# A change to a kernel

A Trainium2 kernel in Tile for eight cores. Each change is traced through the code before it is run; then its result is given, and at the end why.

## The inputs

From the reference program:

~~~python
D_MODEL = 1024
BATCH = 1
SEQ = 256
DEPTH = 2
FOX_HEADS = 8
FOX_HEAD_DIM = 64
FOX_W = FOX_HEADS * FOX_HEAD_DIM
FORGET_BIAS_MEAN = 3.0
FORGET_W_SCALE = 0.1
RET_HEADS = 8
RET_QK_DIM = 64
RET_V_DIM = 128
RET_QK_W = RET_HEADS * RET_QK_DIM
RET_V_W = RET_HEADS * RET_V_DIM
RET_CHUNK = 128
MLA_HEADS = 8
MLA_Q_RANK = 384
MLA_KV_RANK = 256
MLA_NOPE_DIM = 64
MLA_ROPE_DIM = 32
MLA_V_DIM = 64
MLA_QK_DIM = MLA_NOPE_DIM + MLA_ROPE_DIM
MLA_V_W = MLA_HEADS * MLA_V_DIM
N_BRANCHES = 3
Q_BLOCK = 128
ROPE_THETA = 10000.0
RMS_EPS = 1e-6
D_FF = 3584
N_EXPERTS = 8
TOP_K = 2
N_DENSE = (DEPTH + 1) // 2
N_MOE = DEPTH // 2
IN_SPLITS = (FOX_W, FOX_W, FOX_W, FOX_HEADS,
             RET_QK_W, RET_QK_W, RET_V_W, RET_V_W,
             MLA_Q_RANK, MLA_KV_RANK, MLA_ROPE_DIM,
             N_BRANCHES * D_MODEL)
D_IN = 3 * FOX_W + FOX_HEADS + 2 * RET_QK_W + 2 * RET_V_W + MLA_Q_RANK + MLA_KV_RANK + MLA_ROPE_DIM + N_BRANCHES * D_MODEL
~~~

The reference program's inputs, by name, type and shape, before any split over the cores:

~~~text
x: bfloat16 [1, 256, 1024]
norm_mix_w: bfloat16 [2, 1024]
w_in: bfloat16 [2, 1024, 8360]
fox_f_bias: bfloat16 [2, 8]
ret_gn_w: bfloat16 [2, 1024]
mla_q_norm_w: bfloat16 [2, 384]
mla_kv_norm_w: bfloat16 [2, 256]
mla_w_uq: bfloat16 [2, 384, 768]
mla_w_uk: bfloat16 [2, 256, 512]
mla_w_uv: bfloat16 [2, 256, 512]
w_br_fox: bfloat16 [2, 512, 1024]
w_br_ret: bfloat16 [2, 1024, 1024]
w_br_mla: bfloat16 [2, 512, 1024]
w_out: bfloat16 [2, 1024, 1024]
norm_ffn_w: bfloat16 [2, 1024]
dense_w_gate: bfloat16 [1, 1024, 3584]
dense_w_up: bfloat16 [1, 1024, 3584]
dense_w_down: bfloat16 [1, 3584, 1024]
moe_w_router: bfloat16 [1, 1024, 8]
moe_w_gate: bfloat16 [1, 8, 1024, 3584]
moe_w_up: bfloat16 [1, 8, 1024, 3584]
moe_w_down: bfloat16 [1, 8, 3584, 1024]
final_norm_w: bfloat16 [1024]
~~~

## The kernel

This version passes the check below. Parts that the changes do not touch are left out, as marked.

~~~python
import numpy as np
import ml_dtypes
import concourse.bass as bass
from concourse import mybir
BF = mybir.dt.bfloat16
F16 = mybir.dt.float16
F32 = mybir.dt.float32
I32 = mybir.dt.int32
A = mybir.AluOpType
AF = mybir.ActivationFunctionType
AX = mybir.AxisListType
G8 = [list(range(8))]
ALL = ("core_a", "core_b", "hbm")
EPS = 1e-6
NKT = 8
# ... lines 16 to 35 left out
def _tables():
    ident = np.eye(128, dtype=np.float16)
    p1 = np.zeros((128, 128), np.float16)
    for m in range(128):
        b, i = divmod(m, 64)
        p1[b * 64 + (i + 32) % 64, m] = 1
    p2 = np.zeros((128, 128), np.float16)
    for i in range(32):
        p2[64 + (i + 16) % 32, 64 + i] = 1
    pos = np.arange(256, dtype=np.float32)
    def cs(d):
        inv = 10000.0 ** (-np.arange(0, d, 2, dtype=np.float32) / d)
        ang = pos[:, None] * inv[None, :].astype(np.float32)
# ... lines 49 to 61 stand in the diff
    d = np.arange(256)[None, :] - np.arange(128)[:, None]
    dt = np.where(d[None] >= 0, gam[:, None, None] ** np.maximum(d, 0)[None], 0.0) * 64 ** -0.5
    oh = np.zeros((8, 128, 8), np.float32)
    for e in range(8):
        oh[e, :, e] = 1
    mc = np.zeros((128, 416), np.float16)
# ... lines 68 to 83 stand in the diff
    d_mc = nc.inline_tensor(mc_np, name="c_moe")
    kr_np = np.zeros((4, 8, 32), np.float16)
    for r in range(8):
        for i in range(4):
            kr_np[i, r, 4 * r + i] = 1
    d_kr = nc.inline_tensor(kr_np.reshape(4, 256), name="c_kr")
    mm = nc.tensor.matmul
    V, P, S = nc.vector, nc.gpsimd, nc.scalar
    def use_exp():
        S.preload_act_table_set("natural_log_exp_and_others")
    def use_silu():
        S.preload_act_table(AF.Silu)
# ... lines 96 to 98 left out
    def dma(out, in_):
        i = nc.sync.dma_start(out=out, in_=in_)
        w = WINDOW if len(inflight) > 20 else 6
        if len(inflight) >= w:
            tc.add_manual_dep(i.ins, inflight[-w].ins.name, mybir.DependencyInfo(mybir.DependencyClass.Sync, mybir.DependencyReason.DATA))
        inflight.append(i)
    from contextlib import ExitStack
    with ExitStack() as es:
        es.enter_context(tc.manual_schedule(engines={mybir.EngineType.PE, mybir.EngineType.DVE, mybir.EngineType.Activation, mybir.EngineType.Pool}))
        cp = es.enter_context(tc.sbuf_pool(name="const", bufs=1))
        wp = es.enter_context(tc.sbuf_pool(name="wts", bufs=KRING))
        ap = es.enter_context(tc.sbuf_pool(name="act", bufs=1))
        pp = es.enter_context(tc.psum_pool(name="ps", bufs=1))
        def ps(b, dt=F32, shape=None):
            return pp.tile(shape or [128, 512], dt, name="ps%d" % b, tag="ps%d" % b)
        warmbank = pp.tile([128, 512], F32, name="warm", tag="warm")
        def blk():
            return wp.tile([128, 2048], BF, name="blk", tag="blk")
        x_all = ap.tile([128, 2, 1024], BF, name="x_all", tag="hT")
# ... lines 118 to 124 stand in the diff
        nrow = cp.tile([58, 128], BF, name="nrow")
        V.memset(nrow[:], 0.0)
        gd = nc.gpsimd.dma_start
        gd(out=nrow[0:16, :], in_=ins["norm_mix_w"][:, :].rearrange("l (k p) -> (l k) p", p=128))
        gd(out=nrow[16:32, :], in_=ins["norm_ffn_w"][:, :].rearrange("l (k p) -> (l k) p", p=128))
# ... lines 130 to 132 left out
        gd(out=nrow[42:58, 64:96], in_=ins["mla_kv_norm_w"][:, :].rearrange("l (r p) -> (l r) p", p=32))
        fb = cp.tile([128, 2, 8], BF, name="fb")
        gd(out=fb[:], in_=ins["fox_f_bias"][:, :].partition_broadcast(128))
        x_own = ap.tile([32, 1024], BF, name="x_own", tag="sg")
        nc.sync.dma_start(out=x_own[:], in_=ins["x"][0][bass.ds(pid * 32, 32), :])
# ... lines 138 to 144 stand in the diff
            w = {}
            wi = ins["w_in"][l].rearrange("(k p) c -> p k c", p=128)
            t = blk()
            w["lat"] = t[:, 0:672].rearrange("p (k c) -> p k c", k=8)
            for c0, off, n in ((0, O_LAT, 48), (48, O_LAT + 384, 32), (80, O_LAT + 640, 4)):
                dma(out=w["lat"][:, :, c0:c0 + n], in_=wi[:, :, bass.ds(pid * n + off, n)])
            w["uq"] = t[0:48, 672:1440].rearrange("p (r c) -> p r c", r=8)
            w["uk"] = t[64:96, 672:1184].rearrange("p (r c) -> p r c", r=8)
            w["uv"] = t[64:96, 1184:1696].rearrange("p (r c) -> p r c", r=8)
            def seg(v, c0, off, n):
                h = 4 if n > 64 else 8
                for k in range(0, 8, h):
                    dma(out=v[:, k:k + h, c0:c0 + n], in_=wi[:, k:k + h, bass.ds(off, n)])
            w["qk"] = blk()[:].rearrange("p (k c) -> p k c", k=8)
            w["t"] = blk()[:].rearrange("p (k c) -> p k c", k=8)
            seg(w["qk"], 128, pid * 64 + O_RQ, 64)
            seg(w["qk"], 192, pid * 64 + O_RK, 64)
            dma(out=w["t"][:, :, 192:200], in_=wi[:, :, O_FF:O_FF + 8])
            seg(w["t"], 0, pid * 64 + O_FV, 64)
            seg(w["t"], 64, pid * 128 + O_RV, 128)
            dma(out=w["uq"], in_=ins["mla_w_uq"][l].rearrange("(r p) c -> p r c", p=48))
            dma(out=w["uk"], in_=ins["mla_w_uk"][l].rearrange("(r p) c -> p r c", p=32))
            dma(out=w["uv"], in_=ins["mla_w_uv"][l].rearrange("(r p) c -> p r c", p=32))
# ... lines 168 to 175 stand in the diff
            w["gla"] = blk()[:].rearrange("p (k c) -> p k c", k=8)
            seg(w["gla"], 0, pid * 128 + O_GL, 128)
            seg(w["gla"], 128, pid * 128 + O_GL + 1024, 128)
            seg(w["glb"], 0, pid * 128 + O_GL + 2048, 128)
            t = blk()
            w["brR"] = t[:, 0:1024].rearrange("p (h c) -> p h c", h=8)
            w["brA"] = t[:, 1024:2048].rearrange("p (h c) -> p h c", h=8)
            for h in (0, 4):
                dma(out=w["brR"][:, h:h + 4, :], in_=ins["w_br_ret"][l].rearrange("(h p) c -> p h c", p=128)[:, h:h + 4, :])
            dma(out=w["brA"][0:64], in_=ins["w_br_fox"][l].rearrange("(h p) c -> p h c", p=64))
            dma(out=w["brA"][64:128], in_=ins["w_br_mla"][l].rearrange("(h p) c -> p h c", p=64))
            t = blk()
            w["out"] = t[:, 0:1024]
            dma(out=w["out"], in_=ins["w_out"][l])
            if l == 0:
                gu = {}
                for nm, key in (("g", "dense_w_gate"), ("u", "dense_w_up")):
                    src = ins[key][0].rearrange("(k p) c -> p k c", p=128)
                    gu[nm] = []
                    for k0 in (0, 4):
                        v = blk()[:, 0:1792].rearrange("p (k c) -> p k c", k=4)
                        for k1 in (0, 2):
                            dma(out=v[:, k1:k1 + 2, :], in_=src[:, k0 + k1:k0 + k1 + 2, :])
                        gu[nm] += [v[:, k, :] for k in range(4)]
                v0, v1 = blk(), blk()
                for k in range(2):
                    dma(out=v0[:, 1024 * k:1024 * k + 1024], in_=ins["dense_w_down"][0][128 * k:128 * k + 128])
                P.memset(v1[0:64, 1024:2048], 0.0)
                dma(out=v1[:, 0:1024], in_=ins["dense_w_down"][0][256:384])
                dma(out=v1[64:128, 1024:2048], in_=ins["dense_w_down"][0][384:448])
                wd = [v0[:, 0:1024], v0[:, 1024:2048], v1[:, 0:1024], v1[:, 1024:2048]]
            else:
                wr = t[:, 1024:1088].rearrange("p (k c) -> p k c", k=8)
                dma(out=wr, in_=ins["moe_w_router"][0].rearrange("(k p) e -> p k e", p=128))
                dma(out=mc[:], in_=d_mc[:, :])
            W.append(w)
# ... lines 212 to 216 left out
        def moe_load(released):
            while len(moe) < 42 and NPRE + len(moe) < KRING + released:
                c, kind = divmod(len(moe), 3)
                t = blk()
                if kind < 2:
                    v = t[:].rearrange("p (k c) -> p k c", k=8)
                    for k0 in (0, 4):
                        dma(out=v[:, k0:k0 + 4, :], in_=(mg_, mu_)[kind][:, k0:k0 + 4, 256 * c:256 * c + 256])
                else:
                    v = t[:].rearrange("p (k c) -> p k c", k=2)
                    for k0 in range(2):
                        dma(out=v[:, k0, :], in_=md_[:, 2 * c + k0, :])
                moe.append(v)
        moe_load(0)
# ... lines 231 to 236 stand in the diff
        V.memset(onesh[:], 1.0)
        onesb = cp.tile([128, 128], BF, name="onesb")
        V.memset(onesb[:], 1.0)
        ones = cp.tile([128, 128], F32, name="ones")
        V.memset(ones[:], 1.0)
        wz = cp.tile([128, 512], BF, name="wz")
# ... lines 243 to 249 stand in the diff
        V.memset(zero8[:], 0.0)
        ukx = cp.tile([128, 8, 96], F16, name="ukx")
        P.memset(ukx[64:128], 0.0)
        nc.gpsimd.dma_start(out=ukx[96:100, :, 64:96], in_=d_kr[:, :].rearrange("p (r c) -> p r c", r=8))
        uvx = cp.tile([128, 8, 64], F16, name="uvx")
        P.memset(uvx[64:128], 0.0)
        epst = cp.tile([128, 1], F32, name="epst")
        V.memset(epst[:], EPS)
        def rstd_of(out, ss, n):
            t = ap.tile(list(ss.shape), F32, name="lnv", tag="lnv")
            S.activation(t[:], ss, AF.Ln, bias=epst[0:ss.shape[0], :], scale=1.0 / n)
            S.activation(out, t[:], AF.Exp, scale=-0.5)
        def warm(n):
            for _ in range(n):
                mm(warmbank[:], lhsT=onesb[:], rhs=wz[:], start=True, stop=True)
        ss = ap.tile([128, 2], F32, name="ss0")
        junk = ap.tile([128, 1024], F32, name="junk", tag="sqA")
        S.activation(junk[:], x_all[:, 0, :], AF.Square, accum_out=ss[:, 0:1])
# ... lines 268 to 272 left out
        V.scalar_tensor_tensor(ss[:, 1:2], xmv[:, 0:1], xmv[:, 0:1], xmv[:, 1:2], op0=A.mult, op1=A.add)
        V.tensor_scalar(ss[:, 1:2], ss[:, 1:2], 1024.0, None, op0=A.mult)
        warm(8)
        rs = ap.tile([128, 2], F32, name="rs0")
        rstd_of(rs[:], ss[:], 1024)
        xh = ap.tile([128, 2, 1024], F16, name="xh", tag="latA")
        for b in range(2):
            V.tensor_scalar(xh[:, b, :], x_all[:, b, :], rs[:, b:b + 1], None, op0=A.mult)
        nw = cp.tile([128, 58], F32, name="nw")
        pt = ps(0, BF, [128, 58])
        nc.tensor.transpose(pt[:], nrow[:], identb[0:58, 0:58])
        V.tensor_copy(nw[:], pt[:])
        hT = ap.tile([128, 8, NKT, 32], F16, name="hT", tag="hT")
        for k in range(8):
            pt = ps(1 + k % 6, F16, [128, 256])
            for b in range(2):
                nc.tensor.transpose(pt[:, 128 * b:128 * b + 128], xh[:, b, 128 * k:128 * k + 128], ident)
            V.tensor_scalar(hT[:, :, k, :], pt[:].rearrange("p (r t) -> p r t", t=32), nw[:, k:k + 1], None, op0=A.mult)
        xT = cp.tile([128, 8, 32], F32, name="xT0")
        pt = ps(0, BF, [128, 8, 32])
        for k in range(8):
            nc.tensor.transpose(pt[:, k, :], x_own[:, 128 * k:128 * k + 128], identb[0:32, 0:32])
        V.tensor_copy(xT[:], pt[:])
        def scores(s, qT, kT, decay=None):
            for b in range(2):
# ... lines 298 to 327 stand in the diff
        def attend_v(o, pT, v, r0):
            mm(o[r0:r0 + 64, :], lhsT=v[:, 0, :], rhs=pT[:, 0:256], start=True, stop=False)
            mm(o[r0:r0 + 64, 128:256], lhsT=v[:, 1, :], rhs=pT[:, 256:384], start=False, stop=True)
        def alltoall_sum_norm(ysend, xT, wcol, name, hdt=F16):
            yr = [ap.tile([128, 8, 128], F16, name="yr%d" % i) for i in range(2)]
            use_exp()
            with tc.collective(replica_groups=G8, shared_outs=[y[:] for y in yr], sems=2) as cc:
                n = [cc.remote_dma_broadcast_einops(yr[i][:], ysend[i][:], remote_sem=cc.sems[i], rearrange="R p S f -> S p R f") for i in range(2)]
                for i in range(2):
                    cc.wait_inc(cc.sems[i], n[i], acquire=[yr[i][:]])
            warm(WARM_A2A)
            acc = ps(3, F32, [128, 256])
            for i in range(2):
                for r in range(8):
                    mm(acc[:, 128 * i:128 * i + 128], lhsT=ident, rhs=yr[i][:, r, :], start=(r == 0), stop=(r == 7))
            warm(4)
            xn = cp.tile([128, 8, 32], F32, name="x_" + name)
            V.tensor_tensor(xn[:].rearrange("p k t -> p (k t)"), acc[:], xT[:].rearrange("p k t -> p (k t)"), op=A.add)
            sq = ap.tile([128, 8, 32], BF, name="sq")
            S.activation(sq[:], xn[:], AF.Square)
            sps = ps(4, F32, [128, 32])
            for k in range(8):
                mm(sps[:], lhsT=onesb[:], rhs=sq[:, k, :], start=(k == 0), stop=(k == 7))
            xw = ap.tile([128, 8, 32], F32, name="xw")
            V.tensor_tensor(xw[:], xn[:], nw[:, wcol:wcol + 8].unsqueeze(2).broadcast_to([128, 8, 32]), op=A.mult)
            rr = ap.tile([128, 32], F32, name="rr")
            rstd_of(rr[:], sps[:], 1024)
            h = ap.tile([128, 8, 32], hdt, name="hloc" + str(hdt).split(".")[-1][-2:])
            V.tensor_tensor(h[:], xw[:], rr[:].unsqueeze(1).broadcast_to([128, 8, 32]), op=A.mult)
            return xn, h
        def gather(h):
            hT = ap.tile([128, 8, NKT, 32], F16, name="hT", tag="hT")
            with tc.collective(replica_groups=G8, shared_outs=[hT[:]], sems=1) as cc:
                n = cc.remote_dma_broadcast_einops(
                    hT[:].rearrange("p r k t -> p r (k t)"), h[:].rearrange("p k t -> p (k t)"),
                    remote_sem=cc.sems[0], repeat="R p f -> S p R f")
                cc.wait_inc(cc.sems[0], n, acquire=[hT[:]])
            return hT
        def y_evac(ysend, pst, j, eng):
            o = ysend[j // 2][:].rearrange("p s (m t) -> p s m t", t=32)[:, :, 2 * (j % 2):2 * (j % 2) + 2, :]
            i = pst[:].rearrange("p (m s t) -> p s m t", m=2, t=32)
            if eng == 0:
                V.tensor_copy(o, i)
# ... lines 371 to 380 stand in the diff
            w = W[l]
            def proj(pst, wt, c0, m):
                for k in range(NKT):
                    mm(pst, lhsT=wt[:, k, c0:c0 + m], rhs=hT[:, :, k, :], start=(k == 0), stop=(k == NKT - 1))
            def tok(rows):
                return rows.rearrange("p (b t) -> p b t", b=2)
            pst, psk = ps(0, F32, [128, 256]), ps(6, F32, [128, 256])
            for k in range(NKT):
                mm(pst[0:48, :], lhsT=w["lat"][:, k, 0:48], rhs=hT[:, :, k, :], start=(k == 0), stop=(k == NKT - 1))
                mm(psk[64:100, :], lhsT=w["lat"][:, k, 48:84], rhs=hT[:, :, k, :], start=(k == 0), stop=(k == NKT - 1))
            S.copy(latS[0:48, :], pst[0:48, :])
            V.tensor_copy(latS[64:100, :], psk[64:100, :])
            latA = ap.tile([128, 8, 256], F16, name="latA", tag="latA")
            with tc.collective(replica_groups=G8, shared_outs=[latA[0:100]], sems=1) as cc:
                n = cc.remote_dma_broadcast_einops(latA[0:100], latS[0:100], remote_sem=cc.sems[0], repeat="R p f -> S p R f")
# ... lines 396 to 416 stand in the diff
            f1 = ap.tile([128, 2], F32, name="f1")
# ... lines 418 to 495 stand in the diff
                V.bn_stats(st[:, b, :], ro[:, 128 * b:128 * b + 128])
            for b in range(2):
# ... lines 498 to 538 stand in the diff
            proj(pgb[:, 0:256], w["glb"], 0, 128)
            gt = ap.tile([128, 3, 256], F32, name="gt")
            S.activation(gt[:, 0:2, :], tok(pga[:]), AF.Tanh, scale=0.5)
            S.activation(gt[:, 2, :], pgb[:, 0:256], AF.Tanh, scale=0.5)
# ... lines 543 to 565 stand in the diff
                pst = ps((1, 4, 5, 2)[j])
                for i in range(2):
                    mm(pst[:, 256 * i:256 * i + 256], lhsT=w["out"][:, 128 * (2 * j + i):128 * (2 * j + i) + 128], rhs=mg[:], start=True, stop=True)
                o = ysend[j // 2][:].rearrange("p s (m t) -> p s m t", t=32)[:, :, 2 * (j % 2):2 * (j % 2) + 2, :]
                i = pst[:].rearrange("p (m s t) -> p s m t", m=2, t=32)
                if j % 2:
                    S.mul(o, i, 0.5)
                else:
                    V.tensor_scalar(o, i, 0.5, None, op0=A.mult)
            moe_load(7 if l == 0 else 20)
            if l == 1:
                gp = [ps(b) for b in (0, 1, 2)]
                for t in gp:
                    V.memset(t[:], 0.0)
            if l == 0:
                act0 = ap.tile([128, 4, 256], F16, name="act", tag="oGA")
            xT, h = alltoall_sum_norm(ysend, xT, 16 + 8 * l, "mix%d" % l)
            if l == 0:
                hT = gather(h)
# ... lines 585 to 588 left out
                use_silu()
                warm(WARM_AG)
                pg = ps(5, F32, [128, 256])
                for k in range(NKT):
                    for (o, nm) in ((0, "g"), (64, "u")):
                        mm(pg[o:o + 64, :], lhsT=gu[nm][k][:, 384:448], rhs=hT[:, :, k, :], start=(k == 0), stop=(k == NKT - 1))
                sg = ap.tile([128, 256], F32, name="sg")
                S.activation(sg[64:128, :], pg[0:64, :], AF.Silu)
                V.tensor_tensor(act[64:128, 3, :], sg[64:128, :], pg[64:128, :], op=A.mult)
                for j in range(3):
                    pst = ps(j)
                    for (o, nm) in ((0, "g"), (256, "u")):
                        for k in range(NKT):
                            mm(pst[:, o:o + 256], lhsT=gu[nm][k][:, 128 * j:128 * j + 128], rhs=hT[:, :, k, :], start=(k == 0), stop=(k == NKT - 1))
                    sg = ap.tile([128, 256], F32, name="sg")
                    S.activation(sg[:], pst[:, 0:256], AF.Silu)
                    V.tensor_tensor(act[:, j, :], sg[:], pst[:, 256:512], op=A.mult)
                ypst = [ps(b) for b in (6, 0, 1, 2)]
# ... lines 607 to 616 left out
                hT = gather(h)
                warm(WARM_AG)
            else:
                lps = ps(5, F32, [128, 8])
                for k in range(NKT):
                    for q in range(4):
                        mm(lps[32 * q:32 * q + 32, :], lhsT=h[:, k, :], rhs=wr[:, k, :], start=(k == 0), stop=(k == NKT - 1), tile_position=(0, 32 * q))
                tps = ps(6, F16, [128, 256])
                for q in range(4):
                    for i in range(2):
                        nc.tensor.transpose(tps[32 * q:32 * q + 32, 128 * i:128 * i + 128], h[:, 2 * q + i, :], ident)
                htok = ap.tile([128, 256], BF, name="htok")
                S.copy(htok[:], tps[:])
                hA = ap.tile([128, 8, 256], BF, name="hA", tag="hT")
# ... lines 631 to 633 left out
                with tc.collective(replica_groups=G8, shared_outs=[lgA[:], hA[:]], sems=2) as cc:
                    n0 = cc.remote_dma_broadcast_einops(lgA[:], lg[:], remote_sem=cc.sems[0], repeat="R p f -> S p R f")
                    n1 = cc.remote_dma_broadcast_einops(hA[:], htok[:], remote_sem=cc.sems[1], repeat="R p f -> S p R f")
                    cc.wait_inc(cc.sems[0], n0, acquire=[lgA[:]])
                    cc.wait_inc(cc.sems[1], n1, acquire=[hA[:]])
# ... lines 639 to 642 left out
                V.tensor_tensor(ct[:], lgA[:], oneh[:].unsqueeze(1).broadcast_to([128, 8, 8]), op=A.mult)
                le = ap.tile([128, 8], F32, name="le")
                V.tensor_reduce(le[:], ct[:], AX.X, A.add)
# ... lines 646 to 649 left out
                V.tensor_tensor_scan(pre[:, 1:9], msk[:], zero8[:], 0.0, A.add, A.add)
                ee = ap.tile([128, 2, 8], F32, name="ee")
                V.tensor_tensor(ee[:, 0, :], le[:], top[:, :, 0], op=A.subtract)
                V.tensor_tensor(ee[:, 1, :], top[:, :, 1], top[:, :, 0], op=A.subtract)
                S.activation(ee[:], ee[:], AF.Exp)
                warm(8)
                pos = ps(4, F32, [128, 9])
                mm(pos[:, 0:9], lhsT=onesh[0:32, :], rhs=pre[0:32, :], start=True, stop=False)
                mm(pos[:, 0:8], lhsT=lstrict, rhs=msk[0:32, :], start=False, stop=True)
                pm1 = ap.tile([128, 8], F32, name="pm1")
                V.scalar_tensor_tensor(pm1[:], pos[:, 0:8], 1.0, msk[:], op0=A.add, op1=A.mult)
                V.tensor_scalar(pm1[:], pm1[:], -1.0, None, op0=A.add)
                Pm = ap.tile([128, 8, 256], F16, name="Pm", tag="sqA")
                hg = ap.tile([128, 8, 256], BF, name="hg", tag="latA")
                gb = [ps(3), warmbank, ps(5), ps(6)]
# ... lines 665 to 673 left out
                V.tensor_scalar(cf[:, 1:2], pos[:, 8:9], 128.5, 511.0, op0=A.is_gt, op1=A.mult)
                V.tensor_scalar(cf[:, 1:2], cf[:, 1:2], 1.0, None, op0=A.add)
# ... lines 676 to 680 left out
                use_silu()
                for q in range(4):
                    (S.copy if q % 2 else V.tensor_copy)(hg[:, 2 * q:2 * q + 2, :], gb[q][:].rearrange("p (i s) -> p i s", i=2))
                yb = gb
                acts = {}
                def up(f):
                    c, j = divmod(f, 2)
                    pg = gp[f % 3]
                    for (o, wt) in ((0, moe[3 * c]), (256, moe[3 * c + 1])):
                        for k in range(NKT):
                            i = mm(pg[:, o:o + 256].shape_from_register(sr0), lhsT=wt[:, k, 128 * j:128 * j + 128], rhs=hg[:, k, :].shape_from_register(sr0),
                                   start=(k == 0), stop=(k == NKT - 1))
                    sg = ap.tile([128, 256], F32, name="sgm%d" % (f % 2))
                    S.activation(sg[:], pg[:, 0:256], AF.Silu)
                    a = ap.tile([128, 256], BF, name="actm%d" % (f % 3))
                    V.tensor_tensor(a[:], sg[:], pg[:, 256:512], op=A.mult)
# ... lines 697 to 705 left out
                for f in range(28):
# ... lines 707 to 711 left out
                    if f == 1:
                        cwe = ap.tile([128, 8], F32, name="cwe")
                        V.tensor_scalar(cwe[:], ee[:, 1, :], 1.0, None, op0=A.add)
                        V.reciprocal(cwe[:], cwe[:])
                        V.tensor_tensor(cwe[:], cwe[:], ee[:, 0, :], op=A.mult)
                        pw = ps(4)
                        dgw = ap.tile([32, 8, 32], F16, name="dgw")
                        V.tensor_tensor(dgw[:], mc[0:32, 384:416].unsqueeze(1).broadcast_to([32, 8, 32]), cwe[0:32, :].unsqueeze(2).broadcast_to([32, 8, 32]), op=A.mult)
# ... lines 720 to 725 left out
                y16 = ap.tile([128, 2, 1024], F16, name="y16", tag="oGR")
                for sb in range(2):
                    for i in range(2):
                        (S.copy if i else V.tensor_copy)(y16[:, sb, 512 * i:512 * i + 512], yb[2 * sb + i][:])
# ... lines 730 to 745 left out
                with tc.collective(replica_groups=G8, shared_outs=[oall[:]], sems=1) as cc:
                    n = cc.remote_dma_broadcast_einops(oall[:], ot[:], remote_sem=cc.sems[0], repeat="R p f -> S p R f")
                    cc.wait_inc(cc.sems[0], n, acquire=[oall[:]])
# ... lines 749 to 751 left out
~~~

## The check

Each version is built for the chip and then run in the instruction-level simulator with its race detector on. The run must end, and the outputs must be finite and agree with the reference within bounds. A version can fail by a data race, a semaphore race, a deadlock, NaN or inf, wrong values, a read of memory that it has not written, or a refusal by the build. The simulator fills memory that was never written with NaN and refuses most reads of bytes that still belong to an earlier tile. Tile gives a tile its slot at its first write; tiles of one tag take their slots in the order in which the code first writes them, while other ready work may be reordered; a deadlock over slots is found when the kernel is built. The race detector takes semaphore waits and drains, with what follows from them, as order. Queue order serves between TensorE's matmuls and transposes, except in the row-tile case below; on another engine it does not order a compute instruction's write after an earlier compute instruction's read, whatever the distance. It also counts as data races, when nothing orders them, two engines on one PSUM bank and 32-partition quadrant, reads included; two matmuls from different row tiles of one tiling mode into one bank and quadrant; and two Pool instructions in which different Q7 cores both read or both write the same 16 partitions, the cores being counted from each operand's start partition. A wait on an engine's compute instruction covers its earlier compute instructions. Most reads of SBUF or PSUM bytes last written under another tensor's name are refused, padding included.

## Change 1, to the kernel above

~~~diff
--- before.py
+++ after.py
@@ -49,13 +49,13 @@
         return np.cos(ang).T, np.sin(ang).T
     c, s = cs(64)
     cos_r = np.concatenate([c, c, c, c], 0)
-    sin_r = np.concatenate([-s, s, -s, s], 0)
+    sin_r = np.concatenate([s, -s, s, -s], 0)
     c, s = cs(32)
     cos_m = np.concatenate([np.ones((64, 256)), c, c, np.zeros((32, 256))], 0)
     sin_m = np.concatenate([np.zeros((64, 256)), -s, s, np.zeros((32, 256))], 0)
-    ch = np.concatenate([ident, p1, p2, cos_r, sin_r, cos_m, sin_m], 1).astype(np.float16)
     u = (np.arange(128)[:, None] <= np.arange(128)[None, :]).astype(np.float32)
     negu = np.concatenate([-u, 1.0 - u], 1)
+    ch = np.concatenate([ident, p1, p2, cos_r, sin_r, cos_m, sin_m, negu], 1).astype(np.float16)
     mask = np.where(np.arange(128)[None, :] <= np.arange(128)[:, None], 0.0, -1e30)
     cb = np.concatenate([np.eye(128), mask], 1).astype(ml_dtypes.bfloat16)
     gam = 1.0 - 2.0 ** (-5.0 - np.arange(8, dtype=np.float64))
@@ -68,16 +68,15 @@
     mc[0:32, 0:128] = np.tile(np.arange(32)[:, None] < np.arange(32)[None, :], (1, 4))
     mc[:, 128:384] = np.arange(256)[None, :]
     mc[:, 384:416] = np.tile(np.eye(32), (4, 1))
-    return ch, negu, cb, dt.astype(np.float32).reshape(1024, 256), oh.reshape(1024, 8), mc
+    return ch, cb, dt.astype(np.float32).reshape(1024, 256), oh.reshape(1024, 8), mc
 KRING = 30
 WARM_A2A = 10
 WARM_AG = 13
 WINDOW = 3
 def kernel(tc, ins, outs):
     nc = tc.nc
-    ch_np, negu_np, cb_np, dt_np, oh_np, mc_np = _tables()
+    ch_np, cb_np, dt_np, oh_np, mc_np = _tables()
     d_ch = nc.inline_tensor(ch_np, name="c_half")
-    d_negu = nc.inline_tensor(negu_np, name="c_negu")
     d_cb = nc.inline_tensor(cb_np, name="c_bf")
     d_dt = nc.inline_tensor(dt_np, name="c_decay")
     d_oh = nc.inline_tensor(oh_np, name="c_onehot")
@@ -118,7 +117,7 @@
         xv = ins["x"][0].rearrange("(b p) f -> p b f", p=128)
         for b in range(2):
             nc.sync.dma_start(out=x_all[:, b, :], in_=xv[:, b, :])
-        ch = cp.tile([128, 1408], F16, name="ch")
+        ch = cp.tile([128, 1664], F16, name="ch")
         nc.sync.dma_start(out=ch[:, 0:128], in_=d_ch[:, 0:128])
         cb = cp.tile([128, 256], BF, name="cb")
         nc.sync.dma_start(out=cb[:], in_=d_cb[:, :])
@@ -138,7 +137,6 @@
         oneh = cp.tile([128, 8], F32, name="oneh")
         nc.sync.dma_start(out=oneh[:], in_=d_oh[bass.ds(pid * 128, 128), :])
         dtab = cp.tile([128, 256], F32, name="dtab")
-        negu = cp.tile([128, 256], F32, name="negu")
         mc = cp.tile([128, 416], F16, name="mc")
         W = []
         for l in range(2):
@@ -168,8 +166,7 @@
             seg(w["qk"], 0, pid * 64 + O_FQ, 64)
             seg(w["qk"], 64, pid * 64 + O_FK, 64)
             if l == 0:
-                dma(out=ch[:, 128:1408], in_=d_ch[:, 128:1408])
-                dma(out=negu[:], in_=d_negu[:, :])
+                dma(out=ch[:, 128:1664], in_=d_ch[:, 128:1664])
                 dma(out=dtab[:], in_=d_dt[bass.ds(pid * 128, 128), :])
             w["glb"] = blk()[:].rearrange("p (k c) -> p k c", k=8)
             seg(w["glb"], 128, pid * 128 + O_RG, 128)
@@ -231,6 +228,7 @@
         ident, p1, p2 = ch[:, 0:128], ch[:, 128:256], ch[:, 256:384]
         cosR, sinR = ch[:, 384:640], ch[:, 640:896]
         cosM, sinM = ch[:, 896:1152], ch[:, 1152:1408]
+        negu = ch[:, 1408:1664]
         identb, maskb = cb[:, 0:128], cb[:, 128:256]
         lstrict, iota = mc[0:32, 0:128], mc[:, 128:384]
         onesh = cp.tile([128, 128], F16, name="onesh")
@@ -243,7 +241,7 @@
         V.memset(wz[:], 0.0)
         onek = cp.tile([128, 96], BF, name="onek")
         V.memset(onek[64:128, :], 0.0)
-        V.memset(onek[64:96, :], 1.0)
+        V.memset(onek[64:96, :], 1.5)
         latS = cp.tile([128, 256], F16, name="latS")
         V.memset(latS[:], 0.0)
         zero8 = cp.tile([128, 8], F16, name="zero8")
@@ -298,30 +296,35 @@
                 o0, n = (0, 128) if b == 0 else (128, 256)
                 mm(s[:, o0:o0 + n], lhsT=qT[:, 128 * b:128 * b + 128], rhs=kT[:, 0:n], start=True, stop=False)
                 if decay is not None:
-                    if b:
-                        mm(s[:, o0:o0 + 128], lhsT=decay[:, 0, :], rhs=negu[:, 128:256], start=False, stop=False)
-                    mm(s[:, o0 + n - 128:o0 + n], lhsT=decay[:, b, :], rhs=negu[:, 0:128], start=False, stop=False)
+                    for i in range(2):
+                        if b:
+                            mm(s[:, o0:o0 + 128], lhsT=decay[:, i, 0, :], rhs=negu[:, 128:256], start=False, stop=False)
+                        mm(s[:, o0 + n - 128:o0 + n], lhsT=decay[:, i, b, :], rhs=negu[:, 0:128], start=False, stop=False)
                 mm(s[:, o0 + n - 128:o0 + n], lhsT=identb, rhs=maskb, start=False, stop=True)
-        def softmax_exp(s, tag):
+        COLS = ((0, 128), (128, 256))
+        def softmax_max(s, tag):
             nm = ap.tile([128, 2], F32, name="nm" + tag)
+            for b, (o0, n) in enumerate(COLS):
+                V.tensor_reduce(nm[:, b:b + 1], s[:, o0:o0 + n], AX.X, A.max, negate=True)
+            return nm
+        def softmax_exp(s, nm, tag, scale=None):
             sm = ap.tile([128, 2], F32, name="sm" + tag)
             p = ap.tile([128, 384], F16, name="p" + tag)
-            cols = ((0, 128), (128, 256))
-            for b, (o0, n) in enumerate(cols):
-                V.tensor_reduce(nm[:, b:b + 1], s[:, o0:o0 + n], AX.X, A.max, negate=True)
-            for b, (o0, n) in enumerate(cols):
-                S.activation(p[:, o0:o0 + n], s[:, o0:o0 + n], AF.Exp, bias=nm[:, b:b + 1], accum_out=sm[:, b:b + 1])
+            for b, (o0, n) in enumerate(COLS):
+                S.activation(p[:, o0:o0 + n], s[:, o0:o0 + n], AF.Exp, bias=nm[:, b:b + 1], scale=1.0 if scale is None else scale[:, b:b + 1], accum_out=sm[:, b:b + 1])
             return p, sm
-        def softmax_scale(sm, tag):
+        def softmax_diag(sm, tag):
             V.reciprocal(sm[:], sm[:])
-            dg = ap.tile([128, 2, 128], F32, name="dg" + tag)
+            dg = ap.tile([128, 2, 128], F16, name="dg" + tag)
             for b in range(2):
                 V.tensor_scalar(dg[:, b, :], ident, sm[:, b:b + 1], None, op0=A.mult)
             return dg
-        def attend_t(b, p, tag):
-            pt = ps(b, F16, [128, 384])
+        def attend_t(b, p, dg, tag):
+            pt = ps(b, F32, [128, 384])
             for j in range(3):
-                nc.tensor.transpose(pt[:, 128 * j:128 * j + 128], p[:, 128 * j:128 * j + 128], ident)
+                mm(pt[:, 128 * j:128 * j + 128], lhsT=p[:, 128 * j:128 * j + 128], rhs=dg[:, min(j, 1), :], start=True, stop=True)
+            return pt
+        def attend_c(pt, tag):
             pT = ap.tile([128, 384], F16, name="pT" + tag)
             V.tensor_copy(pT[:], pt[:])
             return pT
@@ -371,10 +374,12 @@
             else:
                 S.copy(o, i)
         uqf = {}
+        gq = cp.tile([48, 16], F32, name="gq")
+        V.tensor_scalar(gq[:], nw[0:48, 42:58], 96 ** -0.5, None, op0=A.mult)
         def fold(l):
             uqf[l] = ap.tile([48, 8, 96], F16, name="uqf")
             g = nw[:, 42 + 8 * l:50 + 8 * l].unsqueeze(2)
-            P.tensor_tensor(uqf[l][:], W[l]["uq"], g[0:48].broadcast_to([48, 8, 96]), op=A.mult)
+            P.tensor_tensor(uqf[l][:], W[l]["uq"], gq[:, 8 * l:8 * l + 8].unsqueeze(2).broadcast_to([48, 8, 96]), op=A.mult)
             P.tensor_tensor(ukx[64:96, :, 0:64], W[l]["uk"], g[64:96].broadcast_to([32, 8, 64]), op=A.mult)
             P.tensor_tensor(uvx[64:96], W[l]["uv"], g[64:96].broadcast_to([32, 8, 64]), op=A.mult)
         for l in range(2):
@@ -396,21 +401,23 @@
                 cc.wait_inc(cc.sems[0], n, acquire=[latA[0:100]])
             if l == 0:
                 fold(0)
-            rqk = ap.tile([128, 256], F16, name="rqk")
-            pqk = ps(1)
-            proj(pqk[:, 256:512], w["qk"], 128, 128)
-            S.copy(rqk[:], pqk[:, 256:512])
-            t1 = ap.tile([128, 256], F32, name="t1")
-            V.tensor_tensor(t1[:], rqk[:], cosR, op=A.mult)
             fv = ap.tile([128, 2, 64], F16, name="fv")
             rv = ap.tile([128, 2, 128], F16, name="rv")
             ff = ap.tile([128, 2, 8], F32, name="ff")
             pT_ = ps(2)
-            for b in range(2):
-                for k in range(NKT):
-                    for q in range(4):
-                        mm(pT_[32 * q:32 * q + 32, 200 * b:200 * b + 200], lhsT=hT[:, 4 * b + q, k, :], rhs=w["t"][:, k, 0:200],
-                           start=(k == 0), stop=(k == NKT - 1), tile_position=(0, 32 * q))
+            pr = ps(1, F32, [128, 256])
+            def proj_t():
+                for b in range(2):
+                    for k in range(NKT):
+                        for q in range(4):
+                            mm(pT_[32 * q:32 * q + 32, 200 * b:200 * b + 200], lhsT=hT[:, 4 * b + q, k, :], rhs=w["t"][:, k, 0:200],
+                               start=(k == 0), stop=(k == NKT - 1), tile_position=(0, 32 * q))
+            if l == 0:
+                proj(pr[:], w["qk"], 128, 128)
+                proj_t()
+            else:
+                proj_t()
+                proj(pr[:], w["qk"], 128, 128)
             tv = pT_[:, 0:400].rearrange("p (b c) -> p b c", b=2)
             V.tensor_tensor(ff[:], tv[:, :, 192:200], fb[:, l, :].unsqueeze(1).broadcast_to([128, 2, 8]), op=A.add)
             V.tensor_tensor(ff[:], ff[:], oneh[:].unsqueeze(1).broadcast_to([128, 2, 8]), op=A.mult)
@@ -418,78 +425,95 @@
             V.tensor_reduce(f1[:], ff[:], AX.X, A.add)
             fa = ap.tile([128, 2], F32, name="fa")
             V.scalar_tensor_tensor(fa[:], f1[:], -1.0, f1[:], op0=A.mult, op1=A.max)
+            S.activation(fa[:], fa[:], AF.Exp, scale=-1.0)
+            S.activation(fa[:], fa[:], AF.Ln, bias=1.0)
             S.copy(fv[:], tv[:, :, 0:64])
             S.copy(rv[:], tv[:, :, 64:192])
-            S.activation(fa[:], fa[:], AF.Exp, scale=-1.0)
-            S.activation(fa[:], fa[:], AF.Ln, bias=1.0)
-            rot = ps(3)
-            mm(rot[:, 0:256], lhsT=p1, rhs=rqk[:], start=True, stop=True)
-            t2 = ap.tile([128, 256], F32, name="t2")
-            V.tensor_tensor(t2[:], rot[:, 0:256], sinR, op=A.mult)
+            t1 = ap.tile([128, 256], F16, name="t1")
+            t2 = ap.tile([128, 256], F16, name="t2")
+            V.tensor_tensor(t1[:], pr[:], cosR, op=A.mult)
+            V.tensor_tensor(t2[:], pr[:], sinR, op=A.mult)
+            pqk = ps(3, F32, [128, 256])
+            proj(pqk[:], w["qk"], 0, 128)
+            rr_ = ps(0)
+            for h in range(2):
+                mm(rr_[0:64, 256 * h:256 * h + 256], lhsT=ident[:, 64 * h:64 * h + 64], rhs=t1[:], start=True, stop=False)
+                mm(rr_[0:64, 256 * h:256 * h + 256], lhsT=p1[:, 64 * h:64 * h + 64], rhs=t2[:], start=False, stop=True)
+            sqA = ap.tile([128, 8, 256], BF, name="sqA", tag="sqA")
+            S.activation(sqA[0:100, 0:3, :], latA[0:100, 0:3, :], AF.Square)
+            P.tensor_tensor(sqA[0:100, 7, :], latA[0:100, 7, :], latA[0:100, 7, :], op=A.mult)
+            V.tensor_tensor(sqA[0:100, 3:7, :], latA[0:100, 3:7, :], latA[0:100, 3:7, :], op=A.mult)
+            bq, bk = ps(4, F32, [128, 256]), ps(5)
+            for r in range(8):
+                mm(bq[0:96, :], lhsT=uqf[l][:, r, :], rhs=latA[0:48, r, :], start=(r == 0), stop=(r == 7))
+                mm(bk[0:96, 0:256], lhsT=ukx[64:100, r, :], rhs=latA[64:100, r, :], start=(r == 0), stop=(r == 7))
             fqT = ap.tile([64, 256], F16, name="fqT")
             fkT = ap.tile([64, 256], F16, name="fkT")
-            proj(pqk[:, 0:256], w["qk"], 0, 128)
-            sqA = ap.tile([128, 8, 256], BF, name="sqA", tag="sqA")
-            V.tensor_tensor(sqA[0:100, 3:8, :], latA[0:100, 3:8, :], latA[0:100, 3:8, :], op=A.mult)
-            S.activation(sqA[0:100, 0:3, :], latA[0:100, 0:3, :], AF.Square)
-            bq, bk = ps(4), ps(5)
+            S.mul(fqT[:], pqk[0:64, :], 0.125)
+            V.tensor_copy(fkT[:], pqk[64:128, :])
+            rT = ap.tile([64, 2, 256], F16, name="rT")
+            S.copy(rT[:], rr_[0:64, :].rearrange("p (h t) -> p h t", h=2))
             for r in range(8):
-                mm(bq[0:96, 256:512], lhsT=uqf[l][:, r, :], rhs=latA[0:48, r, :], start=(r == 0), stop=(r == 7))
-                mm(bk[0:96, 256:512], lhsT=ukx[64:100, r, :], rhs=latA[64:100, r, :], start=(r == 0), stop=(r == 7))
-            for r in range(8):
-                mm(bq[0:96, 0:256], lhsT=onesb[0:48, 0:96], rhs=sqA[0:48, r, :], start=(r == 0), stop=(r == 7))
-                mm(bk[0:96, 0:256], lhsT=onek[64:100, :], rhs=sqA[64:100, r, :], start=(r == 0), stop=(r == 7))
-            S.mul(fqT[:], pqk[0:64, 0:256], 0.125)
-            V.tensor_copy(fkT[:], pqk[64:128, 0:256])
+                mm(bk[0:64, 256:512], lhsT=onek[64:100, 0:64], rhs=sqA[64:100, r, :], start=(r == 0), stop=(r == 7))
+            mr = ap.tile([96, 2, 256], F16, name="mr")
+            S.copy(mr[:, 0, :], bq[0:96, :])
+            S.copy(mr[64:96, 1, :], bk[64:96, 0:256])
             lf = ap.tile([128, 2], F32, name="lf")
             V.scalar_tensor_tensor(lf[:], f1[:], 0.0, fa[:], op0=A.min, op1=A.subtract)
-            lfb = ap.tile([128, 2, 128], F32, name="lfb")
-            V.tensor_scalar(lfb[:, 0, :], ones[:], lf[:, 0:1], None, op0=A.mult)
-            S.activation(lfb[:, 1, :], ones[:], AF.Copy, scale=lf[:, 1:2])
-            lnl = ap.tile([128, 512], F32, name="lnl")
-            lrs = ap.tile([128, 512], F32, name="lrs")
-            S.activation(lnl[0:96, 0:256], bq[0:96, 0:256], AF.Ln, bias=epst[0:96], scale=1.0 / 384)
-            S.activation(lrs[0:96, 0:256], lnl[0:96, 0:256], AF.Exp, scale=-0.5)
-            S.activation(lnl[0:64, 256:512], bk[0:64, 0:256], AF.Ln, bias=epst[0:64], scale=1.0 / 256)
-            S.activation(lrs[0:64, 256:512], lnl[0:64, 256:512], AF.Exp, scale=-0.5)
-            rqT = ap.tile([64, 256], F16, name="rqT")
-            rkT = ap.tile([64, 256], F16, name="rkT")
-            V.tensor_tensor(rqT[:], t1[0:64], t2[0:64], op=A.add)
-            V.tensor_tensor(rkT[:], t1[64:128], t2[64:128], op=A.add)
-            mk = ap.tile([96, 512], F16, name="mqk")
-            S.copy(mk[64:96, 256:512], bk[64:96, 256:512])
+            lfh = ap.tile([128, 2, 2], F16, name="lfh")
+            V.tensor_copy(lfh[:, 0, :], lf[:])
+            V.tensor_tensor(lfh[:, 1, :], lf[:], lfh[:, 0, :], op=A.subtract)
+            lfb = ap.tile([128, 2, 2, 128], F16, name="lfb")
+            V.tensor_tensor(lfb[:].rearrange("p i b t -> p (i b) t"), onesh[:].unsqueeze(1).broadcast_to([128, 4, 128]),
+                            lfh[:].rearrange("p i b -> p (i b)").unsqueeze(2).broadcast_to([128, 4, 128]), op=A.mult)
+            sT = ps(2, F32, [128, 384])
+            mm(sT[:, 0:256], lhsT=rT[:, 1, 0:128], rhs=rT[:, 0, :], start=True, stop=True)
+            mm(sT[:, 256:384], lhsT=rT[:, 1, 128:256], rhs=rT[:, 0, 128:256], start=True, stop=True)
+            rotm = ps(1)
+            mm(rotm[64:96, :], lhsT=p2[64:96, 64:96], rhs=mr[64:96].rearrange("p h t -> p (h t)"), start=True, stop=True)
+            m1 = ap.tile([96, 2, 256], F16, name="m1")
+            m2 = ap.tile([96, 2, 256], F16, name="m2")
+            P.tensor_tensor(m1[64:96], mr[64:96], cosM[64:96].unsqueeze(1).broadcast_to([32, 2, 256]), op=A.mult)
             sf = ps(6, F32, [128, 384])
             scores(sf, fqT, fkT, lfb)
-            V.scalar_tensor_tensor(mk[:, 0:256], bq[0:96, 256:512], 96 ** -0.5, lrs[0:96, 0:256], op0=A.mult, op1=A.mult)
-            V.tensor_tensor(mk[0:64, 256:512], bk[0:64, 256:512], lrs[0:64, 256:512], op=A.mult)
-            sT = ps(0, F32, [128, 384])
-            mm(sT[:, 0:256], lhsT=rkT[:, 0:128], rhs=rqT[:], start=True, stop=True)
-            mm(sT[:, 256:384], lhsT=rkT[:, 128:256], rhs=rqT[:, 128:256], start=True, stop=True)
-            rotm = ps(1)
-            mm(rotm[0:96, :], lhsT=p2[0:96, 0:96], rhs=mk[:], start=True, stop=True)
-            m1 = ap.tile([96, 2, 256], F32, name="m1", tag="mt")
-            m2 = ap.tile([96, 2, 256], F32, name="m2")
-            P.tensor_tensor(m1[:], tok(mk[:]), cosM[0:96].unsqueeze(1).broadcast_to([96, 2, 256]), op=A.mult)
-            pgb = ps(5)
-            proj(pgb[:, 256:512], w["glb"], 128, 128)
-            V.tensor_tensor(m2[:], tok(rotm[0:96, :]), sinM[0:96].unsqueeze(1).broadcast_to([96, 2, 256]), op=A.mult)
-            mr = ap.tile([96, 2, 256], F16, name="mr")
-            V.tensor_tensor(mr[:], m1[:], m2[:], op=A.add)
-            pf, smf = softmax_exp(sf, "f")
+            lnl = ap.tile([64, 256], F32, name="lnl")
+            lrs = ap.tile([64, 256], F32, name="lrs")
+            S.activation(lnl[:], bk[0:64, 256:512], AF.Ln, bias=epst[0:64], scale=1.0 / 384)
+            S.activation(lrs[:], lnl[:], AF.Exp, scale=-0.5)
             aT = ap.tile([128, 384], F16, name="aT")
             V.tensor_tensor(aT[:, 0:256], sT[:, 0:256], dtab[:], op=A.mult)
             V.tensor_tensor(aT[:, 256:384], sT[:, 256:384], dtab[:, 0:128], op=A.mult)
-            eg = ap.tile([128, 256], F32, name="eg", tag="t2")
-            S.activation(eg[:], pgb[:, 256:512], AF.Exp, scale=-1.0)
-            S.activation(eg[:], eg[:], AF.Ln, bias=1.0)
-            sm_ = ps(4, F32, [128, 384])
-            scores(sm_, mr[:, 0, :], mr[:, 1, :])
-            ro = ps(0, F32, [128, 256])
+            ro = ps(2, F32, [128, 256])
             mm(ro[:, 0:128], lhsT=aT[:, 0:128], rhs=rv[:, 0, :], start=True, stop=True)
             mm(ro[:, 128:256], lhsT=aT[:, 128:256], rhs=rv[:, 0, :], start=True, stop=False)
             mm(ro[:, 128:256], lhsT=aT[:, 256:384], rhs=rv[:, 1, :], start=False, stop=True)
-            pTf = attend_t(6, pf, "f")
-            pm, smm = softmax_exp(sm_, "m")
+            val = ps(3, F32, [128, 132])
+            for b in range(2):
+                for r in range(8):
+                    mm(val[:, 128 + b:129 + b], lhsT=sqA[0:48, r, 128 * b:128 * b + 128], rhs=onesb[0:48, 0:1], start=(r == 0), stop=(r == 7))
+                for r in range(8):
+                    mm(val[:, 130 + b:131 + b], lhsT=sqA[64:100, r, 128 * b:128 * b + 128], rhs=onek[64:100, 0:1], start=(r == 0), stop=(r == 7))
+            V.tensor_tensor(m2[64:96], tok(rotm[64:96, :]), sinM[64:96].unsqueeze(1).broadcast_to([32, 2, 256]), op=A.mult)
+            V.tensor_tensor(mr[0:64, 1, :], bk[0:64, 0:256], lrs[:], op=A.mult)
+            V.tensor_tensor(mr[64:96], m1[64:96], m2[64:96], op=A.add)
+            sm_ = ps(4, F32, [128, 384])
+            scores(sm_, mr[:, 0, :], mr[:, 1, :])
+            pgb = ps(0)
+            proj(pgb[:, 256:512], w["glb"], 128, 128)
+            nmf = softmax_max(sf, "f")
+            pf, smf = softmax_exp(sf, nmf, "f")
+            rs4 = ap.tile([128, 4], F32, name="rs4")
+            rstd_of(rs4[:], val[:, 128:132], 384)
+            nmm = softmax_max(sm_, "m")
+            V.tensor_tensor(nmm[:], nmm[:], rs4[:, 0:2], op=A.mult)
+            pm, smm = softmax_exp(sm_, nmm, "m", rs4)
+            mv_ = ap.tile([128, 2, 64], F16, name="mvv")
+            for b in range(2):
+                for r in range(8):
+                    mm(val[:, 64 * b:64 * b + 64], lhsT=latA[64:100, r, 128 * b:128 * b + 128], rhs=uvx[64:100, r, :], start=(r == 0), stop=(r == 7))
+            dgf = softmax_diag(smf, "f")
+            ptf = attend_t(6, pf, dgf, "f")
+            pTf = attend_c(ptf, "f")
             st = ap.tile([128, 2, 6], F32, name="st")
             mv = ap.tile([128, 2, 2], F32, name="mv")
             for b in range(2):
@@ -498,41 +522,30 @@
                 V.bn_aggr(mv[:, b, :], st[:, b, :])
             gr = ap.tile([128, 2], F32, name="gr")
             rstd_of(gr[:], mv[:, :, 1], 1)
+            for b in range(2):
+                S.activation(mv_[:, b, :], val[:, 64 * b:64 * b + 64], AF.Copy, scale=rs4[:, 2 + b:3 + b])
+            eg = ap.tile([128, 256], F32, name="eg")
+            S.activation(eg[:], pgb[:, 256:512], AF.Exp, scale=-1.0)
+            S.activation(eg[:], eg[:], AF.Ln, bias=1.0)
             S.activation(eg[:], eg[:], AF.Exp, scale=-1.0)
+            use_silu()
+            dgm = softmax_diag(smm, "m")
+            ptm = attend_t(4, pm, dgm, "m")
+            pTm = attend_c(ptm, "m")
             o = ps(1, F32, [128, 256])
             attend_v(o, pTf, fv, 0)
-            rkv = ap.tile([128, 2], F32, name="rkv")
-            mv_ = ap.tile([128, 2, 64], F16, name="mvv")
-            for b in range(2):
-                for r in range(8):
-                    mm(rot[:, 256 + 64 * b:320 + 64 * b], lhsT=latA[64:100, r, 128 * b:128 * b + 128], rhs=uvx[64:100, r, :], start=(r == 0), stop=(r == 7))
-            for b in range(2):
-                for r in range(8):
-                    mm(rot[:, 384 + b:385 + b], lhsT=sqA[64:100, r, 128 * b:128 * b + 128], rhs=onek[64:100, 0:1], start=(r == 0), stop=(r == 7))
-            rstd_of(rkv[:], rot[:, 384:386], 256)
-            for b in range(2):
-                S.activation(mv_[:, b, :], rot[:, 256 + 64 * b:320 + 64 * b], AF.Copy, scale=rkv[:, b:b + 1])
+            attend_v(o, pTm, mv_, 64)
+            oS = ap.tile([128, 256], F16, name="oS")
+            S.copy(oS[:], o[:])
             on = ap.tile([128, 2, 128], F16, name="on")
             for b in range(2):
                 V.tensor_scalar(on[:, b, :], ro[:, 128 * b:128 * b + 128], mv[:, b, 0:1], gr[:, b:b + 1], op0=A.subtract, op1=A.mult)
-            pTm = attend_t(4, pm, "m")
             V.tensor_tensor(eg[:], eg[:], pgb[:, 256:512], op=A.mult)
-            onT = ps(3, F16, [128, 256])
+            onT = ps(5, F16, [128, 256])
             for b in range(2):
                 nc.tensor.transpose(onT[:, 128 * b:128 * b + 128], on[:, b, :], ident)
             oR = ap.tile([128, 256], F16, name="oR")
             V.scalar_tensor_tensor(oR[:], onT[:], nw[:, 40 + l:41 + l], eg[:], op0=A.mult, op1=A.mult)
-            dgf, dgm = softmax_scale(smf, "f"), softmax_scale(smm, "m")
-            use_silu()
-            attend_v(o, pTm, mv_, 64)
-            rb = ps(0, F32, [128, 256])
-            for b in range(2):
-                mm(rb[0:64, 128 * b:128 * b + 128], lhsT=ones[:, 0:64], rhs=dgf[:, b, :], start=True, stop=True)
-                mm(rb[64:128, 128 * b:128 * b + 128], lhsT=ones[:, 0:64], rhs=dgm[:, b, :], start=True, stop=True)
-            rbs = ap.tile([128, 256], F32, name="rbs", tag="t1")
-            S.copy(rbs[:], rb[:])
-            oS = ap.tile([128, 256], F16, name="oS")
-            V.tensor_tensor(oS[:], o[:], rbs[:], op=A.mult)
             pga = ps(2)
             for b in range(2):
                 proj(pga[:, 256 * b:256 * b + 256], w["gla"], 128 * b, 128)
@@ -543,23 +556,23 @@
             oGR = ap.tile([128, 8, 256], F16, name="oGR")
             oGA = ap.tile([128, 8, 256], F16, name="oGA")
             with tc.collective(replica_groups=G8, shared_outs=[oGR[:], oGA[:]], sems=2) as cc:
+                n1 = cc.remote_dma_broadcast_einops(oGA[:], oS[:], remote_sem=cc.sems[1], repeat="R p f -> S p R f")
                 n0 = cc.remote_dma_broadcast_einops(oGR[:], oR[:], remote_sem=cc.sems[0], repeat="R p f -> S p R f")
-                n1 = cc.remote_dma_broadcast_einops(oGA[:], oS[:], remote_sem=cc.sems[1], repeat="R p f -> S p R f")
+                cc.wait_inc(cc.sems[1], n1, acquire=[oGA[:]])
                 cc.wait_inc(cc.sems[0], n0, acquire=[oGR[:]])
-                cc.wait_inc(cc.sems[1], n1, acquire=[oGA[:]])
-            br = [ps(b, F32, [128, 256]) for b in (0, 3, 6)]
-            for r in range(8):
-                mm(br[1][:], lhsT=w["brR"][:, r, :], rhs=oGR[:, r, :], start=(r == 0), stop=(r == 7))
+            br = [ps(b, F32, [128, 256]) for b in (4, 3, 6)]
             for r in range(8):
                 mm(br[0][:], lhsT=w["brA"][0:64, r, :], rhs=oGA[0:64, r, :], start=(r == 0), stop=(r == 7))
                 mm(br[2][:], lhsT=w["brA"][64:128, r, :], rhs=oGA[64:128, r, :], start=(r == 0), stop=(r == 7))
+            for r in range(8):
+                mm(br[1][:], lhsT=w["brR"][:, r, :], rhs=oGR[:, r, :], start=(r == 0), stop=(r == 7))
             mt_ = ap.tile([128, 3, 256], F32, name="mt", tag="mt")
-            for b in (1, 0, 2):
+            for b in (0, 2, 1):
                 V.scalar_tensor_tensor(mt_[:, b, :], gt[:, b, :], 1.0, br[b][:], op0=A.add, op1=A.mult)
-                if b == 0:
-                    V.tensor_tensor(mt_[:, 0, :], mt_[:, 0, :], mt_[:, 1, :], op=A.add)
+                if b == 2:
+                    V.tensor_tensor(mt_[:, 0, :], mt_[:, 0, :], mt_[:, 2, :], op=A.add)
             mg = ap.tile([128, 256], F16, name="mg")
-            V.tensor_tensor(mg[:], mt_[:, 0, :], mt_[:, 2, :], op=A.add)
+            V.tensor_tensor(mg[:], mt_[:, 0, :], mt_[:, 1, :], op=A.add)
             warm(4)
             ysend = [ap.tile([128, 8, 128], F16, name="ysend%d" % i) for i in range(2)]
             for j in range(4):
~~~

### Trace

1. Hunks, in the diff's order.
   - Tables: `sin_r` changes sign by halves. `negu` joins `ch` as f16 columns 1408:1664, and its own tensor, tile and DMA go. `ch` grows to 1664 columns.
   - `onek[64:96]` becomes 1.5.
   - `scores` takes a decay of shape [128,2,2,128] and loops over two parts. Softmax splits into `softmax_max`, `softmax_exp` (with `scale`) and `softmax_diag` (f16). `attend_t` becomes matmuls into F32 PSUM, with the copy moved to `attend_c`.
   - `gq` [48,16] is new, and `fold` multiplies `uq` by it.
   - The layer body: `pr` in bank 1, `pqk` in 3, `rr_` in 0, `bq` in 4, `bk` in 5, `sT` and `ro` in 2, `rotm` and `o` in 1, `val` [128,132] in 3, `pgb` in 0, `onT` in 5. `sqA` is split over ACT, Pool and DVE.
   - The two broadcasts swap order, `br` uses banks (4,3,6), and the merge order is 0, 2, 1.

2. Does the new `sin_r` still rotate correctly? Output row m needs x[m'] times the old sine at m, with m' = m±32. The product is now `t2 = pr*sinR`, permuted afterwards by `p1`, so the table needs at m' the old value of m. For m=0 the old value is -s and m'=32; the new second quarter is -s. For m=32, m'=0 and the new first quarter is +s. The algebra holds.

3. `rr_` for h=0 writes columns 0:256 with `ident` (start) and then `p1` (stop); h=1 does the same at 256:512. The second start clears bits only after the first group has ended. `rT[:,0]` is q and `rT[:,1]` is k, since RQ sits at weight columns 128:192. `sT` uses k as lhsT, as `aT` against the decay table needs.

4. Decay in f16: `lfh[:,0]` is the rounded value and `lfh[:,1]` the remainder, and both are added through `for i in range(2)`. `negu` holds 0, 1 and -1, exact in f16. `decay[:, i, b, :]` is [128,128]. `lfb` is written whole from `onesh`, which is set to 1.0 earlier. Nothing is lost here.

5. MLA scaling. `bq` is unnormalised, with 96**-0.5 folded in by `gq`. Scores have queries on partitions, so `scale[:, b:b+1]` is the per-query rstd, and `nmm` is multiplied by `rs4[:, 0:2]` first, which keeps the bias consistent. For the KV side, 1.5·sum/384 equals sum/256, so `rs4[:,2:4]` and `lrs` are the right statistics.

6. Rope part: `p2[64:96, 64:96]` with `mr[64:96]` gives K=32 at row 64 and output partitions 64:96. `mr[64:96]` is overwritten by m1+m2 after both of its readers in the code, and Tile tracks that. DVE inputs `m1[64:96]` and `m2[64:96]` start in one quadrant. `mr[:, 0, :]` is written on 0:96, `mr[64:96, 1]` from `bk`, and `mr[0:64, 1]` from `lrs`. Every byte read by `scores` has a writer.

7. Attention: `pt[k,q] = sum p[q',k] dg[q',q]`, with `min(j, 1)` choosing block 0 for j=0 and block 1 for j=1 and 2. That matches the layout of `p`. In `attend_v`, the K=128 operands keep the full array.

8. Bank reuse, with all four engines manually ordered. Bank 0: `pst`, `rr_`, `pgb`; `rT` is copied before `proj(pgb...)`. Bank 2: `pT_` is last read by `S.copy(rv...)`, then `sT` is read by `aT`, then `ro` by `on`, then `pga`. Bank 3: `pqk`, read by `fqT` and `fkT`, then `val`, then `br[1]`. Bank 4: `bq`, `sm_`, `ptm`, `br[0]`. Bank 5: `bk`, `onT`. Bank 1: `pr`, `rotm`, `o`. Each last reader precedes the next first write in the code, so no slot cycle appears.

9. Which row tiles write each bank? `bq` takes K=48 from partition 0, while `bk` takes K=36 from partition 64, for the keys and also for `onek[64:100, 0:64]`. Two row tiles, but each has its own bank.

10. `val` is different. For b=0:
   `mm(val[:, 128 + b:129 + b], lhsT=sqA[0:48, r, ...], rhs=onesb[0:48, 0:1] ...)` runs for r=0..7 and writes column 128 on partitions 0:128.
   Next, `mm(val[:, 130 + b:131 + b], lhsT=sqA[64:100, r, ...], rhs=onek[64:100, 0:1] ...)` runs r=0..7 and writes column 130 on the same 128 partitions.
   K=48 at partition 0 needs a 64-row tile at row 0; K=36 at partition 64 needs a 64-row tile at row 64. M=128 in both. So this is one tiling mode with two row tiles, both writing bank 3 in all four quadrants. For b=1 it repeats with columns 129 and 131: the row tile alternates 0, 64, 0, 64.

11. Does something order r=7 of the first group against r=0 of the second? No line between them involves another engine. Both read `sqA`, already complete for `bk`'s sums or waited for by the first group, and a wait on an input does not wait for the earlier matmul. `val` is one tile, so there is no slot release between. The Trainium skill's PSUM page says different row tiles cannot access one bank at the same time and that software must synchronise them. Queue order does not serve across row tiles of one tiling mode in one bank and quadrant, and Tile gives these two TensorE writes queue order only. Disjoint columns do not help, because the conflict goes by bank and quadrant. The same page reports silently wrong sums at one or two columns.

12. The replaced code kept these apart: row-64 sums in `rot` beside row-64 `uvx` products, and row-0 sums in `bq`. The alternation in one bank is new. The later `uvx` matmuls into `val` are row 64 and come after ACT's read of the statistics, so they add nothing.

13. Pool: `sqA[0:100, 7, :]` and `m1[64:96]` touch different tensors in their reads and writes, except for shared constants that are read on one core map. The operands of `fold` keep their start partitions. The swapped collective order keeps one semaphore per transfer, and each wait names its own count.

14. Weighing: formulas, bank lifetimes and operand rules close. The one fault is step 10, present on every schedule because PE order is fixed by the code, and in layer 0 already. The forecast is that the race detector reports a PSUM conflict between the `sqA[0:48]` and `sqA[64:100]` matmuls into `val`, ahead of any comparison of values.

Verdict before the run: it fails with a data race (chance of passing: 6 in 100).

### Result

The version failed with a data race.

~~~text
concourse.bass_interp.WorkerRaceCondition: Worker process crashed during simulation: 1 (exit code 1), 2 (exit code 1), 3 (exit code 1), 4 (exit code 1), 5 (exit code 1), 6 (exit code 1), 7 (exit code 1), 8 (exit code 1)
Worker 1 raised bass_rust.PsumBankConflict: PSUM bank conflict (core 0): PE WRITE(ps3_564) and the earlier PE WRITE(ps3_564) both use PSUM bank 4, partitions 0-31, and nothing orders them: the earlier instruction is PE instruction #362 and engine PE is only synchronized with PE instructions through #318. PSUM collision: two Tensor Engine matmuls from different row tiles (stationary operands at SBUF partitions 0 and 64, tiling mode 64x128) write the same PSUM bank quadrant (partitions 0-127 and 0-127) without ordering. The PE array runs different row tiles of one tiling mode concurrently; on tr [cut]
Prior Instruction I-572 :  PE Matmult out=[dt.float32@ps3_564_set+128:[[132, 128], [1, 1]]] in=[dt.bfloat16@onesb_258_set:[[128, 48], [1, 1]], dt.bfloat16@sqA_488_set+1792:[[2048, 48], [1, 128]]] start_tensor_calc=False stop_tensor_calc=True tile_size=(64, 128) tile_position=(0, 0) ldweights=False  layer=timed_kernel
Current Instruction I-573 :  PE Matmult out=[dt.float32@ps3_564_set+130:[[132, 128], [1, 1]]] in=[dt.bfloat16@onek_264_set+6144:[[96, 36], [1, 1]], dt.bfloat16@sqA_488_set+131072:[[2048, 36], [1, 128]]] start_tensor_calc=True stop_tensor_calc=False tile_size=(64, 128) tile_position=(64, 0) ldweights=False  layer=timed_kernel
Prior Instruction Traceback:
File "kernel.py", line 493, in kernel
mm(val[:, 128 + b:129 + b], lhsT=sqA[0:48, r, 128 * b:128 * b + 128], rhs=onesb[0:48, 0:1], start=(r == 0), stop=(r == 7))
~~~

## Trying a fix

Steps 10 and 11 found it: I-572, PE #362, is r=7 into `val` column 128 at tile (0, 0); I-573 opens column 130 at (64, 0), both 64x128 in `ps3_564`, bank 4, with PE synchronized only through #318. The KV sums need another tiling mode.

~~~diff
--- before.py
+++ after.py
@@ -241,5 +241,5 @@
         V.memset(wz[:], 0.0)
         onek = cp.tile([128, 96], BF, name="onek")
-        V.memset(onek[64:128, :], 0.0)
+        V.memset(onek[:], 0.0)
         V.memset(onek[64:96, :], 1.5)
         latS = cp.tile([128, 256], F16, name="latS")
@@ -493,5 +493,5 @@
                     mm(val[:, 128 + b:129 + b], lhsT=sqA[0:48, r, 128 * b:128 * b + 128], rhs=onesb[0:48, 0:1], start=(r == 0), stop=(r == 7))
                 for r in range(8):
-                    mm(val[:, 130 + b:131 + b], lhsT=sqA[64:100, r, 128 * b:128 * b + 128], rhs=onek[64:100, 0:1], start=(r == 0), stop=(r == 7))
+                    mm(val[:, 130 + b:131 + b], lhsT=sqA[0:100, r, 128 * b:128 * b + 128], rhs=onek[0:100, 0:1], start=(r == 0), stop=(r == 7))
             V.tensor_tensor(m2[64:96], tok(rotm[64:96, :]), sinM[64:96].unsqueeze(1).broadcast_to([32, 2, 256]), op=A.mult)
             V.tensor_tensor(mr[0:64, 1, :], bk[0:64, 0:256], lrs[:], op=A.mult)
~~~

With K=100 the KV sums use all rows, mixed with 64-row matmuls at row 0 as `scores` already does in one bank. Zeros in `onek[0:64]` keep the sums unchanged; `sqA[48:64]` holds squares of the zeros in `latS`, so no NaN enters. The later row-64 `uvx` products follow ACT's read of the sums. No bank or tile is added. The remaining risk is a later fault or a value bound that the crash hid. Chance of passing: 83 in 100.

The patched version passed the check.

The run confirms that `val` with K=100 KV sums passes the check; the patched version was not run on a chip. The patch cures the fault and adds no wait. It gives up the narrow K=36 reads; the bank plan stays. "The KV sums need another tiling mode" is false as a need: a PSUM tile in another bank would also do. The printed code shows no second place to mend.

## Why change 1 failed

Different row tiles of one tiling mode may not write one PSUM bank and quadrant unordered, whichever columns they use. The rule is in the message and in the Trainium skill's PSUM page. Before the change, the row-0 sums went to `bq` and the row-64 sums to `bk` and `rot`, all in different banks.

A chip can get these sums wrong: the PSUM page measured silently wrong sums at one or two fp32 columns per matmul, and these write one.

The trace in hindsight. The forecast before the run was right. Steps 10 and 11 decided it: the two row tiles, the shared bank and the missing order. The trace's bank 3 is the tag `ps3`; the message gives its physical bank as 4.

Step 4's "Nothing is lost here" is too strong by the code: the remainder in `lfh[:, 1, :]` is itself rounded to f16, so a small error can remain.

The patched version keeps the sine table, the f16 decay, the bank plan, the broadcast order and the indexing of `rs4`, and it passes within the check's bounds; that proves none of these hunks alone. Step 13's "shared constants that are read on one core map" has no line behind it: the Pool product into `sqA[0:100, 7, :]` reads only `latA`. Its test by tensors is also the wrong one, because the check's rule goes by 16 partitions: counted from the start partition, partitions 64 to 79 belong to core 4 in that product and to core 0 in the product into `m1[64:96]`. What orders the two is a chain: the matmuls into `bk[0:64, 256:512]` read `sqA`, `S.copy(mr[64:96, 1, :], bk[64:96, 0:256])` follows them on the same bank, and the `m1` product reads that copy.

To carry over. When matmuls with stationary operands at different start partitions are moved into one PSUM tile, compare their row tiles, tiling modes and output quadrants. Disjoint columns and queue order do not separate two row tiles of one mode, so widen one group to the full array, with zeros on the added rows of one operand and finite values in the other, order the two by a wait through another engine, or give each its own bank.
